# A change to a kernel

A Trainium2 kernel in raw Bass. Each change is traced through the code before it is run; then its result is given, and at the end why.

## The inputs

From the reference program:

~~~python
D_MODEL = 1024
BATCH = 1
SEQ = 512
DEPTH = 2
GRID_W = 64
CTX_LEN = 256
QBLK = 128
ROPE_THETA = 10000.0
EPS = 1e-6
POOL_GROUPS = 4
POOL_CH = 64
POOL_DIM = POOL_GROUPS * POOL_CH
POOL_WINDOWS = (2, 4, 8, 16)
HEAD_DIM = 64
GQA_HEADS = 12
GQA_KV_HEADS = 4
GQA_GROUP = GQA_HEADS // GQA_KV_HEADS
GQA_Q_DIM = GQA_HEADS * HEAD_DIM
GQA_KV_DIM = GQA_KV_HEADS * HEAD_DIM
L0_IN = POOL_DIM + GQA_Q_DIM + 2 * GQA_KV_DIM
L0_MIX = POOL_DIM + GQA_Q_DIM
MLA_HEADS = 8
MLA_NOPE = 64
MLA_ROPE = 32
MLA_QK = MLA_NOPE + MLA_ROPE
MLA_V = 64
MLA_Q_LORA = 384
MLA_KV_LORA = 256
NA_HEADS = 8
NA_HEAD_DIM = 64
NA_DIM = NA_HEADS * NA_HEAD_DIM
NA_ROWS = 8
NA_COLS = 16
L1_IN = MLA_Q_LORA + MLA_KV_LORA + MLA_ROPE + 3 * NA_DIM
L1_MIX = MLA_HEADS * MLA_V + NA_DIM
FFN_DIM = -(-8 * D_MODEL // (3 * 256)) * 256
DEPTH_2 = 1
N_HEADS = D_MODEL // HEAD_DIM
N_MOBA = N_HEADS // 4
N_FOX = (N_HEADS - N_MOBA) // 2
N_DIL = N_HEADS - N_MOBA - N_FOX
N_ALIBI = N_MOBA + N_DIL
def setup_inputs(seed=0):
    out = dict(first_inputs(seed))
    for name, value in second_inputs(seed + 1).items():
        if name != "x":
            out[name + "_2"] = value
    return out
def setup_inputs(seed=0):
    import zlib
    import numpy as np
    out = dict(_drawn_inputs(seed))
    spreads = {}
    factors = {'l0_norm_mix': 3.039,
     'l0_pool_scale': 3.076,
     'l0_q_gain': 8.0,
     'l0_k_gain': 8.0,
     'l1_norm_mix': 6.691,
     'l1_mla_q_a_gain': 8.0,
     'l1_mla_kv_a_gain': 4.081,
     'l1_mla_q_gain': 8.0,
     'l1_mla_k_gain': 8.0,
     'l1_na_q_gain': 8.0,
     'l1_na_k_gain': 8.0,
     'l1_na_rpb': 8.0,
     'attn_norm_2': 2.983,
     'q_gain_2': 6.324,
     'k_gain_2': 6.273,
     'out_gain_2': 37.494,
     'mlp_norm_2': 10.606}
    for name, (base, spread) in spreads.items():
        noise = np.random.default_rng([zlib.crc32(name.encode()), seed]).standard_normal(out[name].shape)
        drawn = base * np.exp(spread * noise) if base else spread * noise
        out[name] = jnp.asarray(drawn.astype(out[name].dtype))
    for name, factor in factors.items():
        out[name] = (out[name] * factor).astype(out[name].dtype)
    return out
~~~

## The kernel

This version passes the check below. Parts that the changes do not touch are left out, as marked.

~~~python
from contextlib import ExitStack
import numpy as np
import concourse.bass as bass
from concourse import mybir
ALU = mybir.AluOpType
ACT = mybir.ActivationFunctionType
F32 = mybir.dt.float32
F32R = mybir.dt.float32r
AX_X = mybir.AxisListType.X
P = 128
D = 1024
KD = D // P
# ... lines 13 to 32 left out
def shape_tables():
    p = np.arange(P)
    same64 = (p[:, None] // HD == p[None, :] // HD)
    mats = np.zeros((P, 7, P), np.float32)
# ... lines 37 to 62 left out
    for g, w in enumerate(POOL_W):
        for lo_t, n in ((0, TX), (TX, TC)):
            t = np.arange(n)
            cnt = np.clip(t - w // 2 + w, 0, n) - np.clip(t - w // 2, 0, n)
# ... lines 67 to 90 left out
def build(nc, A, out):
    with ExitStack() as ctx:
        def sb(name, shape, dt=F32):
            return ctx.enter_context(nc.sbuf_tensor(name, shape, dt))
        def sem(name):
            return ctx.enter_context(nc.semaphore(name))
# ... lines 97 to 111 left out
        mats = sb("mats", [P, 6, P])
# ... lines 113 to 117 left out
        cs = sb("cs", [P, KD, 32])
# ... lines 119 to 127 left out
        G = [ctx.enter_context(nc.psum_tensor(f"G{i}", [P, 1024], F32)) for i in range(4)]
# ... lines 129 to 133 left out
        af, bf = plain_a[:], plain_b[:]
        def part(base, at, *dims):
            n = int(np.prod(dims))
            v = base[:, at:at + n]
            if len(dims) == 1:
                return v
            return v.rearrange("p (a b) -> p a b", a=dims[0])
        ident, ones_d, blk64, ones_q, ones_kv, rot64 = (mats[:, i, :] for i in range(6))
        halves = vrow[:, 0, :]
        q0T, k0T = part(bf, 0, 6, T), part(bf, 6 * T, 2, T)
        PB = 8 * T
        UPW = 8 + TX + 8 + 8 + TC + 8
        upad, ptmp = part(bf, PB, 2, UPW), part(bf, PB + 2 * UPW, 2, UPW)
        dT = part(bf, PB + 4 * UPW, 2, T)
        nrm0, rsm0 = part(bf, PB + 2 * T, T), part(bf, PB + 3 * T, 6, P)
        v0 = part(vreg, 0, 6, GKV * HD)
        nqT, nkT = part(bf, 0, 4, TX), part(bf, 4 * TX, 4, T)
        nv = part(bf, 5120, 6, NAH * HD)
        ckvn, cqn = part(bf, 8192, 2, T), part(bf, 9728, 3, TX)
        mqT, mkT = part(af, 0, MH, TX), part(af, MH * TX, MH, T)
        o1 = part(af, 10240, 4, TX)
        mvx, mvc = part(bf, 10240, 4, 512), part(vreg, 0, 2, 512)
        tab_a, tab_b = part(af, 4096, 4, 768), part(af, 0, 4, 512)
        namask, rpb_rows = ssq[:], arow[:].rearrange("p a b -> p (a b)").rearrange("p (a b) -> p a b", a=4)
        ot12, nrm2 = rope, vreg[:, 1024:1024 + TX]
        craw = part(vreg, 0, 3, TX)
        krbuf = ssq
        invb, invt = ssq[:, 0:TX], stat[:, 2, 0:16]
        krr, krsq = part(ssq, 0, 6, MROPE), part(ssq, 192, 6, MROPE)
        krt = [part(ssq, 384 + 128 * i, 4, MROPE) for i in range(2)]
        krb, krs = ssq[:, 640:646], ssq[:, 648:654]
        tcos, tsin = (part(rope[:, 0, :], 128 * i, 4, MROPE) for i in range(2))
        rgain = [rope[:, 0, 256 + MROPE * i:256 + MROPE * i + MROPE] for i in range(2)]
        cosg = [part(rope[:, 1, :], 256 * i, 4, MROPE) for i in range(2)]
        sing = [part(rope[:, 1, :], 256 * i + 128, 4, MROPE) for i in range(2)]
        wkv1 = rt[:].rearrange("p a b -> p (a b)")
        kvraw = part(bf, 5120, 2, T)
        q2T, k2T, v2 = part(bf, 0, 8, TX), part(bf, 4096, 8, TX), part(bf, 8192, 4, D)
        ot3 = part(af, 0, 2, TX)
        foxtab = af[:, 1024:1024 + 7680].rearrange("p (a b c) -> p a b c", a=3, b=2)
        slopetab = [rt, part(af, 8704, 2, TX)]
        band0, sel = part(af, 9728, TX), part(af, 10240, N_FOX, P)
        diag3, ssg3 = part(af, 11008, TX), part(af, 11520, TX)
# ... lines 177 to 182 left out
        nrm3 = part(bf, 4096, KD, TX)
        fhi = big_b[:, 0:4096].rearrange("p (k t) -> p k t", k=KD)
        flo = big_b[:, 4096:8192].rearrange("p (k t) -> p k t", k=KD)
        gsig = part(vreg, 0, 3, TX)
# ... lines 187 to 193 stand in the diff
            def __init__(self, tiles):
                self.tiles = tiles
            def __getitem__(self, at):
                return self.tiles[at[1]][:, at[2]]
# ... lines 198 to 224 left out
        plan = {}
        cnt = {"r": 0, "u": 0, "g": 0, "a": 0}
# ... lines 227 to 229 left out
        def use_ring(n_dmas=1):
            r = cnt["r"]
            cnt["r"] += 1
            before = ring_total[r - RING] if r >= RING else 0
            ring_total.append(before + 16 * n_dmas)
            return r
        def plan_unit(key, split=True, n_dmas=1, r=None):
# ... lines 237 to 239 left out
            if split:
                u = cnt["u"]
                cnt["u"] += 1
                unit_ring.append(r)
            plan[key] = (u, r, cnt["g"])
            cnt["g"] += 1
        def plan_aux(key, group=None):
            if group is None:
                group = cnt["g"]
                cnt["g"] += 1
            plan[key] = (cnt["a"], group)
            cnt["a"] += 1
            return group
        def plan_ada(l, i):
            for q in range(4):
                plan_unit(("ada", l, i, q), split=False)
                if q:
                    cnt["g"] -= 1
                    plan["ada", l, i, q] = plan["ada", l, i, q][:2] + (cnt["g"] - 1,)
# ... lines 259 to 262 left out
        for i in (1, 2):
            for q in range(4):
                plan["ada", 0, i, q] = (None, None, cnt["g"])
            cnt["g"] += 1
# ... lines 267 to 277 left out
        def plan_inputs(st, units, vts, sums, two=(), ada=(), deferred=None):
            seq = []
            open_group = None
            early = None
            for n in range(len(units) + 2):
                if n < len(units):
                    plan_unit((st, "U", n), True, 2 if n in two else 1, early)
                    early = None
                    seq.append(("U", n))
                if n == 1 and deferred is not None:
                    plan_aux(("spread", deferred), plan_aux(("norm", deferred)))
# ... lines 289 to 295 stand in the diff
                if n - 1 in vts:
                    plan_aux((st, "V", n - 1))
                    seq.append(("V", n - 1))
                if n - 1 in sums:
                    open_group = plan_aux((st, "S", n - 1), None if sums[n - 1]["start"] else open_group)
                    seq.append(("S", n - 1))
                if n - 2 in sums and sums[n - 2]["rope"]:
                    plan_aux((st, "R", n - 2))
                    seq.append(("R", n - 2))
            plan[st, "seq"] = seq
# ... lines 306 to 327 left out
        LAST_GAIN = (0, 3)
        ADA_IN0 = [LAST_GAIN, None] + [(0, 4 + i) for i in range(8)]
        ADA_WOUT0 = [(1, i) for i in range(7)]
        ADA_DOWN0 = [None] + [(1, 7 + i) for i in range(5)]
        plan_inputs("in0", L0_COLS, L0_V, S0, two=L0_Q, ada=ADA_IN0)
        plan_aux(("pool", 0))
        plan_aux(("pool", 1))
        def plan_square(key, ada=()):
            early = None
            n_dmas = 5 if key == ("wout", 0) else 1
            for m in range(KD):
                plan_unit(key + (m,), n_dmas=n_dmas, r=early)
                early = None
                if 0 < m <= len(ada) and ada[m - 1]:
                    plan_aux(("adaT",) + ada[m - 1])
                if m < len(ada) and ada[m]:
                    early = use_ring(n_dmas)
                    plan_ada(*ada[m])
# ... lines 346 to 460 left out
        class Pairs:
            def __init__(self, st, units, per, lag, banks, wide, spread):
# ... lines 463 to 469 left out
                for un in units:
# ... lines 471 to 474 left out
                    for g in range(len(groups)):
                        if g % 3 == 1:
                            n_dve += 1
                            self.by.append(("ptd", n_dve))
                        else:
                            n_act += 1
                            self.by.append(("pta", n_act))
                    self.act.append(n_act)
                    self.dve.append(n_dve)
                self.base.append(len(self.by))
# ... lines 485 to 489 left out
            def bank(self, key):
                b = self.use[key] % 2
                return G[3][:, 512 * b:512 * b + 512]
            def scores(self, n, h):
                b = 512 * (n % 2) if self.banks == 2 else 0
                return G[h][:, b:b + self.units[n]["w"]]
# ... lines 496 to 549 left out
            if 3 <= n < PA3.n + 3:
                PA3.take(("pv", n - 3))
        PH = {}
        def stage_sems(st, *names):
            for n in names:
# ... lines 555 to 561 stand in the diff
        stage_sems("norm5", "inv")
        stage_sems("latent", "hi", "lo")
        stage_sems("lat", "wkv", "cos", "gain", "table", "krsq", "step", "square", "ss", "std", "tok", "vcopy")
        stage_sems("att2", "rpb0", "rpb1", "mask", "table")
        stage_sems("fin", "x", "copy", "out")
# ... lines 567 to 587 left out
        stage_sems("att3", "slope", "foxtab", "cumrow", "foxrow", "rowfree", "square", "added", "gsum", "gcopy", "gstd",
# ... lines 589 to 593 left out
        def when(what, count):
            return PH[what], count + BASE.get(what, 0)
        def product_of(key, j=0):
            u, r, _ = plan[key]
            if r is None:
                return PH["set", "staged"], key[2]
# ... lines 600 to 609 left out
            eng.sem_inc(gfree[group_of(key) % 4], 1)
        def ps(key, n=T, rows=P):
            return G[group_of(key) % 4][0:rows, 0:n]
        block = ctx.enter_context(nc.Block())
        @block.sync
# ... lines 615 to 621 stand in the diff
                r = plan["ada", l, i, q][1]
                if r >= RING:
                    sp.wait_ge(raw_free[r % RING], r // RING)
                sp.dma_start(raw[:, r % RING].rearrange("p (a b) c -> p a (b c)", a=2),
                             w[:, 2 * q:2 * q + 2, 512 * i:512 * i + 512]).then_inc(landed[r % RING], 16)
            with nc.allow_non_contiguous_dma(reason="small vectors"):
                def rows_of(name, width=P):
                    return A[name].rearrange("(a p) -> a p", p=width)
                two = lambda name, w: A[name].rearrange("a (b p) -> (a b) p", p=w)
                sp.dma_start(ident, A["mats"][:, 0]).then_inc(PH["set", "cond"], 16)
                sp.wait_ge(*when(("set", "zero"), 1))
                for key, src in (("c", two("c", P)), ("c_ctx", rows_of("c_ctx"))):
                    sp.dma_start(vrow[VC[key]:VC[key] + KD, 1, :], src).then_inc(PH["set", "cond"], 16)
                for q in range(RING):
                    load_ada(0, 0, q)
                sp.dma_start(ones_d, A["mats"][:, 1]).then_inc(PH["set", "ones"], 16)
                for q in range(4):
                    load_staged(1, q)
                at = 0
                for name in ("l0_ada_b", "l0_norm_mix", "l0_norm_ffn", "l1_ada_b", "l1_norm_mix", "l1_norm_ffn"):
                    n = A[name].shape[0] // P
                    sp.dma_start(vrow[at:at + n, 0, :], rows_of(name)).then_inc(PH["set", "rows"], 16)
                    at += n
                for key, src in (("an2", two("attn_norm_2", P)),
# ... lines 646 to 648 left out
                                 ("q2", A["q_gain_2"].rearrange("a (b c) d -> (a b) (c d)", c=2)),
                                 ("k2", A["k_gain_2"].rearrange("a (b c) d -> (a b) (c d)", c=2))):
                    n = src.shape[0]
                    sp.dma_start(vrow[VC[key]:VC[key] + n, 1, :], src).then_inc(PH["set", "rows"], 16)
                for key, name in (("q0", "l0_q_gain"), ("k0", "l0_k_gain"), ("nq", "l1_na_q_gain"), ("nk", "l1_na_k_gain")):
                    for i in range(2):
                        sp.dma_start(vrow[VC[key]:VC[key] + 1, 1, HD * i:HD * i + HD],
                                     A[name].rearrange("(a p) -> a p", a=1)).then_inc(PH["set", "rows"], 16)
                for key, name in (("mq", "l1_mla_q_gain"), ("mk", "l1_mla_k_gain")):
                    sp.dma_start(vrow[VC[key]:VC[key] + 1, 1, 0:HD],
# ... lines 659 to 665 stand in the diff
                if r >= RING:
                    sp.wait_ge(raw_free[r % RING], r // RING + j)
                at = 0
                for src, width in blocks:
                    ins = sp.dma_start(raw[:, r % RING, 0:rows, at:at + width], src)
                    ins.then_inc(landed[r % RING], 16)
                    at += width
            def ada(l, i):
                for q in range(4):
                    load_ada(l, i, q)
# ... lines 676 to 684 stand in the diff
                def tile(m):
                    if key == ("wout", 0):
                        paired_rows(m)
                        return
                    load(plan[key + (m,)][1], [(w[:, :, P * m:P * m + P], P)], rows=rows)
                for m in range(KD):
                    if not (0 < m <= len(ada_groups) and ada_groups[m - 1]):
                        tile(m)
                    if m < len(ada_groups) and ada_groups[m]:
                        tile(m + 1)
                        ada(*ada_groups[m])
            def paired_rows(m):
                r = plan["wout", 0, m][1]
                cols = slice(P * m, P * m + P)
                heads = A["l0_w_out"][POOL_ROWS:, :].rearrange("(g h j p) n -> h p g j n", g=2, h=2, j=3)
                if r >= RING:
                    sp.wait_ge(raw_free[r % RING], r // RING)
                sp.dma_start(raw[:, r % RING, 0:2, :], columns("l0_w_out")[:, 0:2, cols]).then_inc(landed[r % RING], 16)
                for h in range(2):
                    for g in range(2):
                        sp.dma_start(raw[HD * h:HD * h + HD, r % RING, 2 + 3 * g:5 + 3 * g, :],
                                     heads[h][:, g, :, cols]).then_inc(landed[r % RING], 16)
            def relative_rows(t):
                with nc.allow_non_contiguous_dma(reason="small table"):
                    for head in (2 * t, 2 * t + 1):
                        for r in range(TX // GRID):
                            src = bass.AP(pad_dram.tensor, (head * 15 + 7 - r) * 47, [[1, 16], [47, 8], [1, 32]])
                            sp.dma_start(rpb_rows[16 * r:16 * r + 16, head % 4].rearrange("p (a b) -> p a b", a=8),
                                         src).then_inc(PH["att2", f"rpb{t % 2}"], 16)
            def square_matrix(name, l):
                w = columns(name) if len(A[name].shape) == 2 else A[name].rearrange("a (k p) n -> p (a k) n", p=P)
                r0 = plan["wout", l, 0][1]
                with sp.Fori(0, 2) as j:
                    for b in range(4):
                        load(r0 + b, [(w[:, :, bass.ds((j * 4 + b) * P, P)], P)], j)
            def ffn(l, ups, down, chunks):
                for c, (f0, nf) in enumerate(chunks):
                    r0 = plan["up", l, c, 0][1]
                    per = 4 // len(ups)
                    with sp.Fori(0, nf // per) as j:
# ... lines 725 to 731 left out
                    with sp.Fori(0, 2) as j:
# ... lines 733 to 738 left out
            sp.wait_ge(*when(("in0", "rotated"), 8))
            sp.dma_start(wkv1, wkv[:, 1, :]).then_inc(PH["lat", "wkv"], 16)
            inputs("in1", "l1_w_in", L1_COLS)
            for i, (w, width) in enumerate(((wq[:, 0], 768), (wq[:, 1], 768), (wq[:, 2], 768), (wkv[:, 0], 1024))):
                r = LATW[i]
                sp.wait_ge(raw_free[r % RING], r // RING)
                sp.dma_start(raw[:, r % RING].rearrange("p a b -> p (a b)")[:, 0:width],
# ... lines 746 to 748 left out
            for t in (2, 3):
                sp.wait_ge(*when(("att2", "table"), 2 * (t - 1)))
# ... lines 751 to 755 left out
            up2 = A["w_up_2"].rearrange("a (k p) n -> p (a k) n", p=P)
            down2 = A["w_down_2"].rearrange("a (k p) n -> p (a k) n", p=P)
            ffn(2, [up2], down2, FF2_CHUNKS)
            for t in range(4):
                sp.wait_ge(*when(("fin", "copy"), t + 1))
                sp.dma_start(out[0, P * t:P * t + P, :], ostage[:, t, :]).then_inc(PH["fin", "out"], 16)
            sp.wait_ge(*when(("fin", "out"), 64))
        @block.gpsimd
        def _(pool):
            pool.memset(vrow[:, 1, :], 0.0).then_inc(PH["set", "zero"], 1)
            pool.memset(cs[:], 0.0).then_inc(PH["set", "cszero"], 1)
# ... lines 767 to 769 left out
            with nc.allow_non_contiguous_dma(reason="small table"):
                pool.dma_start(zrow[0:NAH * 15, :], A["l1_na_rpb"].rearrange("h r c -> (h r) c")).then_inc(PH["set", "padrow"], 16)
            pool.wait_ge(*when(("set", "padrow"), 16))
            pool.tensor_copy(zpad[0:NAH * 15, 8:39], zrow[0:NAH * 15, ::-1]).then_inc(PH["set", "pad"], 1)
# ... lines 774 to 939 left out
        def _(act):
# ... lines 941 to 954 left out
            def ada(l, i):
                act.wait_ge(*product_of(("ada", l, i, 3)))
                turn = i + 12 * l
                if turn >= 2:
                    act.wait_ge(*auxiliary(("adaT", (turn - 2) // 12, (turn - 2) % 12)))
                key = ("ada", l, i, 3)
                release(act.activation(arow[:, turn % 2, :], G[group_of(key) % 4][:, 0:512], ACT.Copy), key)
# ... lines 962 to 1191 left out
            def ffn(l, chunks, ranges, last_i):
# ... lines 1193 to 1195 left out
                for c, (f0, nf) in enumerate(chunks):
# ... lines 1197 to 1200 left out
                    def gated_turn(j):
                        for b in range(4):
# ... lines 1203 to 1205 left out
                            if b % 2 == 0:
# ... lines 1207 to 1209 left out
                                act.activation(qr[:, b // 2, 0:n], G[g][:, 0:n], ACT.Silu).then_inc(PH[sems, "act"], 1)
# ... lines 1211 to 1246 left out
                    for m in range(KD):
# ... lines 1248 to 1251 left out
                        if l == 0 and last and m < len(ADA_DOWN0) and ADA_DOWN0[m]:
                            ada(*ADA_DOWN0[m])
# ... lines 1254 to 1258 left out
            act.dma_start(xtok[:, 0:4, :], A["x"].rearrange("a (t p) d -> p (a t) d", p=P)).then_inc(PH["set", "xload"], 16)
            act.dma_start(xtok[:, 4:6, :], A["ctx"].rearrange("a (t p) d -> p (a t) d", p=P)).then_inc(PH["set", "cload"], 16)
            act.wait_ge(*auxiliary("cond"))
            act.wait_ge(*when(("set", "cszero"), 1))
            act.activation(cs[:, :, 0], ps("cond")[:, 0:KD], ACT.Silu)
            act.activation(cs[:, :, 1], ps("cond")[:, KD:2 * KD], ACT.Silu).then_inc(PH["set", "silu"], 1)
# ... lines 1265 to 1270 left out
            for t in range(6):
                if t == 4:
                    act.wait_ge(*when(("set", "cload"), 16))
                ins = act.activation(bf[:, D * t:D * t + D], xtok[:, t, :], ACT.Square, accum_out=stat[:, 2, t:t + 1])
# ... lines 1275 to 1278 left out
            ada(0, 0)
            ada(0, 1)
# ... lines 1281 to 1285 left out
                act.sem_inc(PH["set", "xact"], 1)
            act.wait_ge(*auxiliary("vec"))
            act.dma_start(halves[0:12], A["mats"][0:12, 6]).then_inc(PH["set", "halves"], 16)
            ada(0, 2)
# ... lines 1290 to 1300 left out
            ada(*LAST_GAIN)
# ... lines 1302 to 1304 left out
            with nc.allow_non_contiguous_dma(reason="small vectors"):
                act.dma_start(rope[:], A["rope"][:, 0:2]).then_inc(PH["set", "tables"], 16)
                act.dma_start(dT, A["icnt"]).then_inc(PH["set", "icnt"], 16)
                act.dma_start(bfox[:], A["b_forget_2"].rearrange("a b -> b a")).then_inc(PH["set", "b"], 16)
                act.wait_ge(*when(("set", "poolz"), 1))
                for g in range(4):
                    o = HD * (g % 2)
                    act.dma_start(poolw[o:o + HD, g // 2, o:o + HD], A["l0_pool_w"][g]).then_inc(PH["set", "poolw"], 16)
            def pool_tile(i):
                def f(key):
                    g = ps(key)
                    act.activation(upad[:, i, 8:8 + TX], g[:, 0:TX], ACT.Copy)
                    ins = act.activation(upad[:, i, 24 + TX:24 + T], g[:, TX:T], ACT.Copy)
                    release(ins, key)
                return f
            inputs("in0", S0, L0_V, 12, {n: pool_tile(i) for i, n in enumerate(L0_POOL)}, ada_groups=ADA_IN0)
            for i in range(2):
                key = ("pool", i)
# ... lines 1323 to 1329 left out
            act.dma_start(rope[:, 0, 0:256], A["tokrope"]).then_inc(PH["lat", "cos"], 16)
            for i, name in enumerate(("l1_mla_q_gain", "l1_mla_k_gain")):
                act.dma_start(rgain[i], bass.AP(A[name].tensor, HD, [[0, P], [1, MROPE]])).then_inc(PH["lat", "gain"], 16)
# ... lines 1333 to 1341 left out
            act.dma_start(namask, A["namask"].rearrange("p a b -> p (a b)")).then_inc(PH["att2", "mask"], 16)
# ... lines 1343 to 1347 left out
            act.dma_start(band12[:], A["band"][:, 1:3, 0:TX]).then_inc(PH["set", "band"], 16)
# ... lines 1349 to 1367 left out
            act.dma_start(band0, A["band"][:, 0, 0:TX]).then_inc(PH["set", "tri"], 16)
            act.dma_start(sel[0:N_FOX], A["sel"]).then_inc(PH["set", "tri"], 16)
            act.dma_start(tri, A["band"][:, 3, 3 * P:4 * P]).then_inc(PH["set", "tri"], 16)
# ... lines 1371 to 1374 left out
        def _(pe):
            def take_group(g):
                if g >= 4:
                    pe.wait_ge(gfree[g % 4], g // 4)
            def unit(key, rhi, rlo, ranges, k_tiles=KD, j=0, h_ready=None, between={}):
# ... lines 1380 to 1383 left out
                for k in range(k_tiles):
                    if h_ready is not None:
                        pe.wait_ge(*when(h_ready[:2], k + 1 + (h_ready[2] if len(h_ready) > 2 else 0)))
                    for t0, w in ranges:
                        o = G[g % 4][:, t0:t0 + w]
# ... lines 1389 to 1395 left out
            def first_units(keys, ranges_of, h_ready, rhs=(hhi, hlo), order=range(KD), after=0, between={}):
                for key in keys:
                    _, r, g = plan[key]
                    pe.wait_ge(raw_free[r % RING], r // RING + 1)
                    take_group(g)
                steps = [(at, i) for at in range(KD - 2) for i in range(len(keys))]
                steps += [(at, i) for i in range(len(keys)) for at in range(KD - 2, KD)]
                for at, i in steps:
# ... lines 1404 to 1406 left out
                    for t0, w in ranges_of(i):
                        o = G[g % 4][:, t0:t0 + w]
# ... lines 1409 to 1415 left out
            def ada(l, i):
                g = plan["ada", l, i, 0][2]
                take_group(g)
                for q in range(4):
                    r = plan["ada", l, i, q][1]
                    pe.wait_ge(landed[r % RING], ring_total[r])
                    w = raw[:, r % RING].rearrange("p (a b) c -> p a (b c)", a=2)
                    for k in range(2):
                        cg = 2 * (q % 2) + k
# ... lines 1425 to 1430 stand in the diff
                key = ("ada", l, i, 3)
                pe.wait_ge(gfree[group_of(key) % 4], group_of(key) // 4 + 1)
                pe.wait_ge(*when(("set", "adasel"), 1))
                take_group(g)
                for b in range(4):
                    mm = pe.matmul(G[g % 4][:, 2 * b:2 * b + 2], arow[:, turn % 2, P * b:P * b + P], adasel[:],
                                   start=True, stop=True)
                aux(mm)
            def latent_rows():
# ... lines 1440 to 1443 left out
                for n in range(LAT + 2):
                    if n < LAT:
                        a, g = plan["lat", "rows", n]
                        take_group(g)
# ... lines 1448 to 1451 left out
                        for k, w in enumerate(weights):
                            for t0 in range(0, width, 512):
                                t1 = min(t0 + 512, width)
                                mm = pe.matmul(G[g % 4][:, t0:t1], x[:, k], w[:, t0:t1], start=k == 0,
                                               stop=k == len(weights) - 1)
                        aux(mm)
                    if n >= 2:
                        a, g = plan["lat", "turn", n - 2]
                        take_group(g)
                        pe.wait_ge(*when(("lat", "tok"), n - 1))
                        for h in range(MH):
                            mm = pe.transpose(G[g % 4][0:MQK, P * h:P * h + P], tokens_of(n - 2)[:, h], ident)
                        aux(mm)
            def latent_key_rows():
                a, g = plan["lat", "kr"]
                take_group(g)
                pe.wait_ge(*when(("in1", "kr"), 1))
                for t in range(6):
                    mm = pe.transpose(G[g % 4][:, MROPE * t:MROPE * t + MROPE], krbuf[HD:MQK, P * t:P * t + P],
# ... lines 1471 to 1474 left out
            def norm(i, n):
                a, g = plan["norm", i]
                pe.wait_ge(*when((f"res{i}", "ssq"), KD))
                take_group(g)
                for t in range(n // P):
                    mm = pe.matmul(G[g % 4][:, t:t + 1], ssq[:, P * t:P * t + P], ones_d[:, 0:1], start=True, stop=True)
                aux(mm)
                a, g = plan["spread", i]
                take_group(g)
                pe.wait_ge(*when((f"norm{i}", "diag"), 1))
                for t0 in range(0, n, 512):
                    w = min(512, n - t0)
                    mm = pe.matmul(G[g % 4][:, t0:t0 + w], ones_d, rsb[:, 0, t0:t0 + w], start=True, stop=True)
                aux(mm)
            def mean_squares(i):
                a, g = plan["norm", i]
                pe.wait_ge(*when((f"res{i}", "ssq"), KD))
                take_group(g)
                for t in range(4):
                    mm = pe.matmul(G[g % 4][:, t:t + 1], ssq[:, P * t:P * t + P], ones_d[:, 0:1], start=True, stop=True)
                aux(mm)
            def spread_roots(i):
                a, g = plan["spread", i]
                pe.wait_ge(*when((f"norm{i}", "diag"), 1))
                aux(pe.matmul(G[g % 4][:, 0:TX], ones_d, rsb[:, 0, 0:TX], start=True, stop=True))
            def late_norm(i):
                return {2: lambda: mean_squares(i), KD - 1: lambda: spread_roots(i)}
            def inputs(st, sums, vts, rhs, n_units, ranges_of, h_ready=None, deferred=None):
                vs = sorted(vts)
                for op, n in plan[st, "seq"]:
                    if op in ("A", "AT"):
                        if n != LAST_GAIN:
                            (ada if op == "A" else ada_turn)(*n)
                        continue
                    if op == "U":
                        if deferred is not None and n < 2:
# ... lines 1511 to 1517 stand in the diff
                        continue
                    a, g = plan[st, op, n]
                    if op == "V":
                        i = vs.index(n)
                        pe.wait_ge(*when((st, "vcopy"), i + 1))
                        take_group(g)
                        tiles = 4 if st == "in2" else 6
                        for t in range(tiles):
                            mm = pe.transpose(G[g % 4][:, P * t:P * t + P], tmp[:, i % 2, P * t:P * t + P], ident)
                    elif op == "S":
                        it = sums[n]
                        pe.wait_ge(*when((st, "square"), it["s"] + 1))
                        if it["start"]:
                            take_group(g)
                        for t0 in range(0, it["n"], 512):
                            w = min(512, it["n"] - t0)
                            mm = pe.matmul(G[g % 4][:, t0:t0 + w], it["mat"], sq[:, it["s"] % 2, t0:t0 + w],
                                           start=it["start"], stop=it["stop"])
                    else:
                        it = sums[n]
                        pe.wait_ge(*when((st, "normed"), normed_before(sums, it["s"] + 1)))
                        take_group(g)
                        mm = pe.matmul(G[g % 4][:, 0:TX], rot64, it["dst"][:, 0:TX], start=True, stop=True)
# ... lines 1541 to 1561 left out
            def pair_turn(C, n, g):
# ... lines 1563 to 1569 left out
                for i, (h, j) in enumerate(C.groups[n][g]):
                    at = 512 * (u % 2) + P * i
                    mm = pe.transpose(G[2][:, at:at + P], C.probs(n, h)[:, P * j:P * j + P], ident)
# ... lines 1573 to 1659 left out
            def square(key, rhs, ranges, k_tiles=KD, ada_groups=(), first_ready=None):
                for m in range(KD):
                    unit(key + (m,), rhs[0], rhs[1], ranges, k_tiles=k_tiles, h_ready=first_ready if m == 0 else None)
                    if 0 < m <= len(ada_groups) and ada_groups[m - 1]:
                        ada_turn(*ada_groups[m - 1])
                    if m < len(ada_groups) and ada_groups[m]:
                        ada(*ada_groups[m])
            def wout(l, rhs, ranges):
                square(("wout", l), rhs, ranges, ada_groups=ADA_WOUT0 if l == 0 else ())
            def ffn(l, chunks, ranges, h_ready):
                per = 4 if l == 2 else 2
                tiles = 0
                for c, (f0, nf) in enumerate(chunks):
# ... lines 1673 to 1678 left out
                    elif c == 0:
# ... lines 1680 to 1696 left out
            aux(pe.transpose(G[g % 4][:, 0:2 * KD], vrow[0:2 * KD, 1, :], ident[0:2 * KD, 0:2 * KD]))
            pe.wait_ge(*when(("set", "silu"), 1))
            def turn_tokens(m):
                a, g = plan["xin", m]
                take_group(g)
# ... lines 1702 to 1717 stand in the diff
            for m in range(4):
                turn_tokens(m)
            ada_staged(1)
            for m in range(4, KD):
# ... lines 1722 to 1725 left out
            take_group(g)
            for t0, w in X_CTX:
                mm = pe.matmul(G[g % 4][:, t0:t0 + w], ones_d, rsb[:, 0, t0:t0 + w], start=True, stop=True)
# ... lines 1729 to 1731 left out
            take_group(g)
            pe.transpose(G[g % 4][:, 0:P], vrow[:, 0, :], ident)
            aux(pe.transpose(G[g % 4][:, P:P + VROWS2], vrow[0:VROWS2, 1, :], ident[0:VROWS2, 0:VROWS2]))
            ada_turn(0, 0)
            ada_staged(2)
            ada_turn(0, 1)
            ada_turn(0, 2)
# ... lines 1739 to 1741 left out
            for i in range(2):
                a, g = plan["pool", i]
                take_group(g)
                for t0, w in X_CTX:
                    mm = pe.matmul(G[g % 4][:, t0:t0 + w], poolw[:, i, :], dT[:, i, t0:t0 + w], start=True, stop=True)
# ... lines 1747 to 1789 left out
            for t in range(4):
                a, g = plan["xout", t]
                take_group(g)
# ... lines 1793 to 1796 left out
        def _(dve):
            dve_step = PH["set", "steps"]
            chain = [0]
            def mark(ins):
                chain[0] += 1
                return ins.then_inc(dve_step, 1)
# ... lines 1803 to 1941 left out
            def pair_copies(C, n):
                if 0 <= n < C.n and len(C.groups[n]) > 1:
# ... lines 1944 to 1948 left out
                    dve.tensor_copy(C.turned(n)[:, 512:512 + w],
                                    G[2][:, 512 * (u % 2):512 * (u % 2) + w]).then_inc(PH[C.st, "ptd"], 1)
# ... lines 1951 to 2146 left out
            def residual_tiles(keys, i, ranges, gate, ada_groups=()):
                n = sum(r[1] for r in ranges)
                for m in range(KD + 1):
                    if m < KD:
# ... lines 2151 to 2155 left out
                        if 0 < m <= len(ada_groups) and ada_groups[m - 1]:
                            ada_columns(*ada_groups[m - 1])
# ... lines 2158 to 2170 left out
            def ffn(l, chunks, ranges, gate, last_i):
# ... lines 2172 to 2174 left out
                for c, (f0, nf) in enumerate(chunks):
# ... lines 2176 to 2181 left out
                    def gated_turn(j):
                        for b in range(2):
# ... lines 2184 to 2189 left out
                            dve.tensor_tensor(sq[:, b, 0:n], G[gu][:, 0:n], qr[:, b, 0:n], ALU.mult).then_inc(PH[sems, "prod"], 1)
# ... lines 2191 to 2197 left out
                    def plain_turn(j):
                        for b in range(4):
# ... lines 2200 to 2202 left out
                            dve.scalar_tensor_tensor(out=qr[:, b % 2, 0:n], in0=G[g][:, 0:n], scalar=0.0, in1=invb,
# ... lines 2204 to 2225 left out
            mark(dve.memset(eps[:], EPS))
            dve.wait_ge(*when(("set", "cond"), 48))
            dve.tensor_reduce(adasel[:], ident.rearrange("p (a b) -> p b a", b=32)[:, 0:2, :], AX_X,
                              ALU.add).then_inc(PH["set", "adasel"], 1)
            dve.wait_ge(*when(("set", "cond"), 48))
# ... lines 2231 to 2237 stand in the diff
                dve.tensor_copy(xT[:, m, :], ps(key)).then_inc(PH["res0", "x"], 1)
                dve.wait_ge(*when(("res0", "x"), m + 1))
                free(dve, key)
            dve.wait_ge(*when(("norm0", "std"), 1))
# ... lines 2242 to 2252 left out
                dve.tensor_tensor(xn[:, m, :], xT[:, m, :], ps(key), ALU.mult).then_inc(PH["set", "xnorm"], 1)
# ... lines 2254 to 2257 left out
            dve.tensor_copy(vcol[:, 1, 0:VROWS2], ps("vec")[:, P:P + VROWS2]).then_inc(PH["set", "cols"], 1)
            dve.wait_ge(*when(("set", "cols"), 1))
# ... lines 2260 to 2279 left out
                    dve.wait_ge(*when(("norm0", "hi"), k + 1))
                    dve.tensor_tensor(hlo[:, k, :], tmp[:, k % 2, :], hhi[:, k, :].bitcast(F32),
                                      ALU.subtract).then_inc(PH["norm0", "h"], 1)
            first_gain(2)
# ... lines 2284 to 2289 stand in the diff
            for c0, w, d in scaled:
                ins = mark(dve.tensor_scalar(vcol[:, 1, c0:c0 + w], vcol[:, 1, c0:c0 + w], float(d) ** -0.5, None, ALU.mult))
            dve.wait_ge(dve_step, chain[0])
            dve.sem_inc(PH["set", "cols"], 1)
# ... lines 2294 to 2340 left out
            def scaled_unit(n):
# ... lines 2342 to 2345 left out
                elif n == 24:
# ... lines 2347 to 2361 left out
            for t in range(4):
                dve.wait_ge(*auxiliary(("xout", t)))
                dve.tensor_copy(ostage[:, t, :], G[group_of(("xout", t)) % 4][:]).then_inc(PH["fin", "copy"], 1)
# ... lines 2365 to 2390 left out
~~~

## The check

Each version is built for the chip and then run in the instruction-level simulator with its race detector on. The run must end, and the outputs must be finite and agree with the reference within bounds. A version can fail by a data race, a semaphore race, a deadlock, NaN or inf, wrong values, a read of memory that it has not written, or a refusal by the build. The simulator fills memory that was never written with NaN and refuses most reads of bytes that still belong to an earlier tile. The race detector takes semaphore waits and drains, with what follows from them, as order. Queue order serves between TensorE's matmuls and transposes, except in the row-tile case below; on another engine it does not order a compute instruction's write after an earlier compute instruction's read, whatever the distance. It also counts as data races, when nothing orders them, two engines on one PSUM bank and 32-partition quadrant, reads included; two matmuls from different row tiles of one tiling mode into one bank and quadrant; and two Pool instructions in which different Q7 cores both read or both write the same 16 partitions, the cores being counted from each operand's start partition. A wait on an engine's compute instruction covers its earlier compute instructions. Most reads of SBUF or PSUM bytes last written under another tensor's name are refused, padding included.

## Change 1, to the kernel above

~~~diff
--- before.py
+++ after.py
@@ -187,7 +187,10 @@
         cum = rope[:, 0, :]
         lsig = rope[:, 1, :]
         xtok, xn = part(af, 0, 6, D), part(bf, 0, KD, T)
-        staged = {1: part(af, 6144, KD, 512), 2: part(bf, 8192, KD, 512)}
+        def staged(i, q):
+            if i == 3:
+                return part(bf if q < 2 else af, (6144 if q < 2 else 10240) + 1024 * (q % 2), 2, 512)
+            return part(af, 6144 + 1024 * q, 2, 512) if i == 1 else part(bf, 8192 + 1024 * q, 2, 512)
         ostage = part(af, 0, 4, D)
         zpad, zrow = part(bf, 0, 47), part(bf, 128, 31)
         class Tiles:
@@ -289,7 +292,12 @@
                 if 0 < n <= len(ada) and ada[n - 1]:
                     plan_aux(("adaT",) + ada[n - 1])
                     seq.append(("AT", ada[n - 1]))
-                if n < len(ada) and ada[n]:
+                if n < len(ada) and ada[n] == LAST_GAIN:
+                    for q in range(4):
+                        plan[("ada",) + LAST_GAIN + (q,)] = (None, None, cnt["g"])
+                    cnt["g"] += 1
+                    seq.append(("A", LAST_GAIN))
+                elif n < len(ada) and ada[n]:
                     early = use_ring(2 if n + 1 in two else 1)
                     plan_ada(*ada[n])
                     seq.append(("A", ada[n]))
@@ -555,7 +563,7 @@
                 PH[st, n] = sem(f"{st}_{n}")
         stage_sems("set", "xact", "gain", "rest", "xnorm", "cload", "ones", "staged", "cond", "tables", "zero", "rows", "cols", "xload", "padrow", "pad", "poolw", "poolz",
                    "silu", "b", "icnt", "band", "steps", "mats", "cszero", "adasel", "halves", "tri")
-        stage_sems("staged", *[f"{i}{q}" for i in (1, 2) for q in range(4)])
+        stage_sems("staged", *[f"{i}{q}" for i in (1, 2, 3) for q in range(4)])
         stage_sems("in0", "pooling", "pooled", "pooly", "pooldone")
         stage_sems("in1", "kr")
         stage_sems("in2", "fg", "cum", "evac", "gate")
@@ -615,7 +623,7 @@
         def _(sp):
             def load_staged(i, q):
                 w = A["l0_ada_w"].rearrange("(k p) n -> p k n", p=P)
-                sp.dma_start(staged[i][:, 2 * q:2 * q + 2, :],
+                sp.dma_start(staged(i, q),
                              w[:, 2 * q:2 * q + 2, 512 * i:512 * i + 512]).then_inc(PH["staged", f"{i}{q}"], 16)
             def load_ada(l, i, q):
                 w = A[f"l{l}_ada_w"].rearrange("(k p) n -> p k n", p=P)
@@ -659,7 +667,6 @@
                                  A[name].rearrange("(a p) -> a p", a=1)[:, 0:HD]).then_inc(PH["set", "rows"], 16)
                 for q in range(4):
                     load_staged(2, q)
-                sp.dma_start(mats[:, 2:6], A["mats"][:, 2:6]).then_inc(PH["set", "mats"], 16)
             def columns(name):
                 return A[name].rearrange("(k p) n -> p k n", p=P)
             def load(r, blocks, j=0, rows=KD):
@@ -676,9 +683,13 @@
             def inputs(st, name, cols, ada_groups=()):
                 w = columns(name) if len(A[name].shape) == 2 else A[name].rearrange("a (k p) n -> p (a k) n", p=P)
                 for n in range(len(cols)):
-                    if n == 0 or n > len(ada_groups) or not ada_groups[n - 1]:
+                    if n == 0 or n > len(ada_groups) or ada_groups[n - 1] in (None, LAST_GAIN):
                         load(plan[st, "U", n][1], [(w[:, :, c:c + m], m) for c, m in cols[n]])
-                    if n < len(ada_groups) and ada_groups[n]:
+                    if st == "in0" and n == 1:
+                        for q in range(4):
+                            load_staged(3, q)
+                        sp.dma_start(mats[:, 2:6], A["mats"][:, 2:6]).then_inc(PH["set", "mats"], 16)
+                    if n < len(ada_groups) and ada_groups[n] not in (None, LAST_GAIN):
                         load(plan[st, "U", n + 1][1], [(w[:, :, c:c + m], m) for c, m in cols[n + 1]])
                         ada(*ada_groups[n])
             def square_with_ada(key, w, rows, ada_groups):
@@ -1425,6 +1436,16 @@
                         mm = pe.matmul(G[g % 4][32 * cg:32 * cg + 32, 0:512], cs[:, 2 * q + k, :], w[:, k],
                                        start=q < 2, stop=q >= 2)
                     mm.then_inc(raw_free[r % RING], 1)
+            def ada_staged(i):
+                g = plan["ada", 0, i, 0][2]
+                take_group(g)
+                for q in range(4):
+                    pe.wait_ge(PH["staged", f"{i}{q}"], 16)
+                    for k in range(2):
+                        cg = 2 * (q % 2) + k
+                        mm = pe.matmul(G[g % 4][32 * cg:32 * cg + 32, 0:512], cs[:, 2 * q + k, :], staged(i, q)[:, k],
+                                       start=q < 2, stop=q >= 2)
+                mm.then_inc(PH["set", "staged"], 1)
             def ada_turn(l, i):
                 a, g = plan["adaT", l, i]
                 turn = i + 12 * l
@@ -1511,7 +1532,7 @@
                             unit((st, "U", n), rhs[0], rhs[1], ranges_of(n), h_ready=h_ready if n == 0 else None,
                                  between=late_norm(deferred) if n else {})
                         elif n == 0:
-                            late = {1: lambda: ada(*LAST_GAIN), 2: lambda: ada_turn(*LAST_GAIN)} if st == "in0" else {}
+                            late = {1: lambda: ada_staged(3), 2: lambda: ada_turn(*LAST_GAIN)} if st == "in0" else {}
                             first_units([(st, "U", 0), (st, "U", 1)], ranges_of, h_ready, between=late)
                         elif n > 1:
                             unit((st, "U", n), rhs[0], rhs[1], ranges_of(n))
@@ -1702,16 +1723,6 @@
                 for t in range(6):
                     mm = pe.transpose(G[g % 4][:, P * t:P * t + P], xtok[:, t, P * m:P * m + P], ident)
                 aux(mm)
-            def ada_staged(i):
-                g = plan["ada", 0, i, 0][2]
-                take_group(g)
-                for q in range(4):
-                    pe.wait_ge(PH["staged", f"{i}{q}"], 16)
-                    for k in range(2):
-                        cg = 2 * (q % 2) + k
-                        mm = pe.matmul(G[g % 4][32 * cg:32 * cg + 32, 0:512], cs[:, 2 * q + k, :], staged[i][:, 2 * q + k],
-                                       start=q < 2, stop=q >= 2)
-                mm.then_inc(PH["set", "staged"], 1)
             ada(0, 0)
             pe.wait_ge(*when(("set", "xload"), 16))
             pe.wait_ge(*when(("set", "cload"), 16))
@@ -2231,7 +2242,6 @@
             mark(dve.tensor_reduce(qmask[:], ident[0:12, 0:12].rearrange("p (a b) -> p a b", b=2), AX_X, ALU.add))
             mark(dve.memset(zero8[:], 0.0))
             mark(dve.memset(stat[:], 0.0))
-            mark(dve.memset(upad[:], 0.0))
             for m in range(4):
                 key = ("xin", m)
                 dve.wait_ge(*auxiliary(key))
@@ -2284,6 +2294,8 @@
             first_norm(0)
             first_gain(3)
             first_norm(4)
+            dve.wait_ge(PH["set", "staged"], 3)
+            mark(dve.memset(upad[:], 0.0))
             mark(dve.memset(vcol[HD:MQK, 1, VC["mq"]:VC["mk"] + 1], 1.0))
             dve.wait_ge(dve_step, chain[0])
             scaled = ((VC["q2"], 8, HD), (VC["q0"], 1, HD), (VC["nq"], 1, HD), (VC["mq"], 1, MQK))
~~~

### Trace

1. Hunks in order.
   - `staged` becomes a function of (i, q). Image 3 lies at bf 6144..8191 (q 0,1) and af 10240..12287 (q 2,3).
   - The plan gives LAST_GAIN = (0,3) ring `None` and one group.
   - Four semaphores `30`..`33` are added.
   - `load_staged` uses the function.
   - The `mats[:, 2:6]` DMA moves behind unit 1 of in0, together with four staged loads.
   - The `inputs` load conditions on SP treat LAST_GAIN like None.
   - `ada_staged` moves ahead and indexes `staged(i, q)[:, k]`.
   - `late[1]` calls `ada_staged(3)`.
   - The DVE memset of `upad` moves from the start to after `first_norm(4)`, behind `staged >= 3`.

2. Addresses. For i = 1, q = 0..3 the views start at af 6144, 7168, 8192, 9216, each 2 x 512. The old `staged[1][:, 2*q+k]` began at 6144 + 1024q + 512k, so the bytes are the same. For i = 2 the base is bf 8192, again the same. For i = 3, `o1` = part(af, 10240, 4, 512) and `mvx` = part(bf, 10240, 4, 512) already reach 12288, so no access leaves its tensor. Each DMA moves [128, 2, 512] on both sides, source columns 1536..2047, as `load_ada(0, 3, q)` did.

3. Does anything else hold those bytes when SP writes them? xtok is af 0..6143 and staged 1 is af 6144..10239, so af 10240 up is clear of both. In bf, the ACT squares fill `bf[:, D*t:D*t+D]` for t = 0..5, ending at 6143. xn is 8 x 768 = 6144, ending at 6143. staged 2 starts at 8192. Among the overlapping names are upad (6144..7743), ptmp (7744..9343) and nrm0 (7680..8447). The early memset of upad would have raced the DMA, and it is removed. ptmp and nrm0 belong to pooling and attention, after in0's pool products. PE completes those after `ada_staged(3)`. Before `first_norm(4)`, which writes `hlo` there, the printed early code has no other writer.

4. Ring plan, in0. Rings 0..3 go to ada(0,0). At n = 0, U0 takes r = 4 and LAST_GAIN takes no ring; `early` stays None. At n = 1, U1 should take r = 5; the branch that turns None into `use_ring` is in left-out lines 237 to 239, and U0 goes through the same one. `ada[1]` is None. At n = 2, U2 takes 6 and then `early` = 7 for U3, followed by ada(0,4) at 8..11.
   SP: n = 0 loads U0. n = 1 sees LAST_GAIN and loads U1, then the staged loads and mats. n = 2 sees None and loads U2, then `ada_groups[2]` loads U3 and ada(0,4). n = 3 is skipped. Order and plan agree. The last entry (n = 9) preloads unit 10, n = 10 skips it, and n = 11 loads normally. in1 and in2 pass no ada groups here, and `n > len(ada_groups)` short-circuits.

5. Later rings all drop by 4. `for q in range(RING): load_ada(0, 0, q)` covers the four q of one group, so RING is 4 and every slot r % 4 is unchanged while r // 4 falls by one. The lost `raw_free` and landed increments are those of ada(0,3) alone, one use per slot. `ring_total` is rebuilt by the same function. The counts stay in step, in the Fori loops as well.

6. Groups. The old `plan_ada` netted one group; the new code does `cnt["g"] += 1` once. U0, A, U1, AT keep g, g+1, g+2, g+3. All four q of the key exist, so `plan["ada", 0, i, 0][2]` and ACT's `product_of(("ada", 0, 3, 3))` resolve. The latter yields (staged, key[2]) = (staged, 3). PE increments `staged` in the order 1, 2, 3, all from one engine, so no other increment can meet that wait.

7. PE operands. `staged(3, q)[:, k]` is [128, 512] fp32 in SBUF, and the output is 32 partitions at 32*cg in one bank, as in images 1 and 2. cg = 0,1 for q = 0, then 2,3 for q = 1, both with start. q = 2,3 return to 0..3 with start false. Each quadrant's bits are cleared once and then accumulated, as the Trainium skill's PSUM page describes zero regions per bank and quadrant. Each read waits for its own semaphore to reach 16, one DMA per semaphore, which is the full count the DMA page requires.

8. Can the new waits form a cycle? SP reaches `load_staged(3, q)` after U0 and U1, which wait for `raw_free[0] >= 1` and `raw_free[1] >= 1`. PE's early ada(0,0) gives both. So neither the staged loads nor mats depend on in0 compute. DVE runs `first_norm(0)`, then `first_gain(3)`, which needs the LAST_GAIN turn. That turn follows `ada_staged(3)` on PE and ACT's copy. By the time DVE meets `staged >= 3` it is already satisfied. PE at its `between` point 1 needs only early h tiles from `first_norm(0)`. No cycle.

9. mats. Who reads blk64, ones_q, rot64 or ones_kv before the DMA lands? Their uses are the S and R steps, behind the units; ident and ones_d have their own DMAs and semaphores. The `mats` semaphore keeps its single increment of 16. Its waits are not printed, but a wait is independent of where SP issues the DMA, and by step 8 no place for it behind PE's `ada(0, 0)` closes a cycle.

10. upad memset against PE reads and the DMA. The wait at 3 follows PE's last matmul of image 3, which followed each DMA's wait, so both are ordered.
    Against ACT: `pool_tile` writes upad 8..519 and 536..791 after a unit product. U0's product needs all eight h tiles, whose last increment precedes the memset on DVE. That product therefore does not by itself order the memset. An order could come from `cols` at 2, incremented after `dve.wait_ge(dve_step, chain[0])`, which covers the memset, or from DVE's work on in0 if L0_POOL is not first. L0_POOL, ACT's lines 1302 to 1304 and its `inputs` body are left out, so this stays open.

11. Step counter. The removed memset was the fifth `mark`, if no other mark is hidden before it. DVE's own waits use `chain[0]`, which adjusts. An engine waiting for a fixed `steps` value up to 4 (eps, qmask, zero8, stat) is untouched; a wait for 5 would shift. None is printed.

12. Zero pads. The memset still precedes any valid pool use and is fully drained by the dve_step wait. Values are unchanged, since ACT writes only the inner columns. If ACT wrote first, the tiles would be zeroed, which is the same open question as step 10.

13. Semaphores grow by four against the 256 on the core, of which some are reserved. The total cannot be formed from the printed lists.

14. Weighing. Plan, rings, groups, staged bytes and waits all agree. The riskiest new access is the late `upad` memset. `dve.wait_ge(PH["set", "staged"], 3)` closes its image side, and the step wait before the `cols` increment gives the other engines an order to take. Whether ACT takes it is unprinted; if it does not, a data race on upad is met first. The forecast is a pass, with that race as the main alternative.

Verdict before the run: it passes the check (chance of passing: 66 in 100).

### Result

The version failed with a data race.

~~~text
RaceCondition: Single-core race (core 0)
READ(mats) without proper synchronization with prior op WRITE(mats) that updates set_mats to 16, but this READ only waited on set_mats >= 0. The prior op is SDMA packets on HWDGE queue of SP (qSPDynamicHW) engines 0,1,2,3,4,5,6,7,8,9,10,11,12,13,14,15 (#46 on engine 0).
Prior Instruction I-103 :  SP DMACopy out=[dt.float32@mats_set+256:[[768, 128], [1, 512]]] in=[dt.float32@const_mats_dram_set+256:[[896, 128], [1, 512]]] queue=qSPDynamicHW mode=Copy oob_is_err=True cce_op=AluOpType.bypass single_packet=False ant_dge_precooked=True  update:S[set_mats]+=16
Current Instruction I-5321 :  PE Matmult wait:S[gfree1]>=5 out=[dt.float32@G1_set:[[1024, 128], [1, 512]]] in=[dt.float32@scr_set:[[6144, 128], [1, 512]], dt.float32@mats_set+256:[[768, 128], [1, 128]]] start_tensor_calc=True stop_tensor_calc=True tile_size=(128, 128) tile_position=(0, 0) 
~~~

## Trying a fix

The message sets PE matmul I-5321, which reads `mats_set+256`, against the SP DMA I-103. `mats` has 128 columns per matrix, so element 256 starts `blk64`; the 512 columns written are indices 2 to 5. The `gfree1` >= 5 wait covers only the bank. The other operand in `scr_set` is likely `sq`, so this is likely the first S step of in0. Its printed waits are `square` and the bank; nothing up to it covers `set_mats`. Before the change the DMA stood ahead of all in0 loads; likely later SP completions supplied the order. The hunk in `inputs` on SP puts it behind units 0 and 1 and image 3, so their arrival no longer helps. PE must wait for the full 16 before its first S matmul. Waiting there keeps the later DMA and delays no unit; R steps follow on PE.

~~~diff
--- before.py
+++ after.py
@@ -1548,4 +1548,6 @@
                     elif op == "S":
                         it = sums[n]
+                        if st == "in0":
+                            pe.wait_ge(*when(("set", "mats"), 16))
                         pe.wait_ge(*when((st, "square"), it["s"] + 1))
                         if it["start"]:
~~~

The wait takes the DMA's single increment of 16 before `blk64` is read, and PE's later uses of all four matrices follow it. SP issues that DMA after units 0 and 1, whose slots the early `ada(0, 0)` frees, so no cycle arises; group and ring counts stay. The late `upad` memset against ACT's pool copies remains the main risk, since ACT's order rests on left-out lines. A hidden reader of `mats` before the first S step is less likely. Chance of passing: 77 in 100.

The patched version failed with a data race.

~~~text
RaceCondition: Single-core race (core 0)
WRITE(plain_b_50) without proper synchronization with prior op WRITE(plain_b_50) which is DVE instruction #52, but this WRITE is only synchronized with DVE instructions through #51.
Prior Instruction I-16621 : DVE Memset wait:S[set_staged]>=3 out=[dt.float32@plain_b_50_set+6144:[[12288, 128], [1, 1600]]] mode=Const constant=0  update:S[set_steps]++1
Current Instruction I-1961 : ACT Activation wait:S[unit_done]>=3 out=[dt.float32@plain_b_50_set+6152:[[12288, 128], [1, 512]]] in=[dt.float32@G2_set:[[1024, 128], [1, 512]], 0, 1, 0] func=ActivationFunctionType.Copy 
~~~

### A second try, on top of the first

The run no longer stops at the `mats` race; a second fault, which the first hid, now shows. ACT's I-1961 is the first copy in `pool_tile`: it starts at `plain_b` element 6152, which is 6144 + 8, and waits only for `unit_done` >= 3. I-16621 is the `upad` memset, 1600 columns from 6144 and DVE instruction #52; ACT is ordered only through #51. The change moved that memset from the head of DVE's code to behind `first_norm(4)`, so the earlier DVE results on which ACT waits no longer cover it. Moving it back would race the image 3 loads in the same bytes. ACT therefore needs a completion signal of the memset itself before both copies. A new semaphore is surer than `cols`, which may have increments in left-out lines.

~~~diff
--- before.py
+++ after.py
@@ -563,5 +563,5 @@
                 PH[st, n] = sem(f"{st}_{n}")
         stage_sems("set", "xact", "gain", "rest", "xnorm", "cload", "ones", "staged", "cond", "tables", "zero", "rows", "cols", "xload", "padrow", "pad", "poolw", "poolz",
-                   "silu", "b", "icnt", "band", "steps", "mats", "cszero", "adasel", "halves", "tri")
+                   "silu", "b", "icnt", "band", "steps", "mats", "cszero", "adasel", "halves", "tri", "padzero")
         stage_sems("staged", *[f"{i}{q}" for i in (1, 2, 3) for q in range(4)])
         stage_sems("in0", "pooling", "pooled", "pooly", "pooldone")
@@ -1325,4 +1325,5 @@
                 def f(key):
                     g = ps(key)
+                    act.wait_ge(*when(("set", "padzero"), 1))
                     act.activation(upad[:, i, 8:8 + TX], g[:, 0:TX], ACT.Copy)
                     ins = act.activation(upad[:, i, 24 + TX:24 + T], g[:, TX:T], ACT.Copy)
@@ -2299,4 +2300,6 @@
             dve.wait_ge(PH["set", "staged"], 3)
             mark(dve.memset(upad[:], 0.0))
+            dve.wait_ge(dve_step, chain[0])
+            dve.sem_inc(PH["set", "padzero"], 1)
             mark(dve.memset(vcol[HD:MQK, 1, VC["mq"]:VC["mk"] + 1], 1.0))
             dve.wait_ge(dve_step, chain[0])
~~~

DVE raises `padzero` only after its step count covers the memset, and ACT's copies come behind that, so both the write order and the zero pads hold. DVE gets there from the norm and LAST_GAIN work, whose ACT part stands before in0, so no cycle shows. The memset keeps its `mark`, so step counts stay. Risks are one more semaphore and another reader in left-out lines that relied on the old order of `mats` or `upad`. Chance of passing: 80 in 100.

The patched version passed the check.

The pass confirms both waits together. The `padzero` part, not tested alone, cures the second race: `padzero` rises only after the memset is complete. The patched version was not run on a chip.

## Why change 1 failed

Two rules decide the case. From the first message: a read must be ordered behind the DMA that writes its bytes. No edit removed a wait on `mats`; position had protected the read. In `first_units` PE waits on `raw_free`, a count given only after the unit's load has landed (the code that gives it is left out). The Trainium skill's DMA page says that a semaphore increment lands only after every earlier write from that SDMA engine, across its queues, and these [128, ...] transfers use all 16 engines. After the change the next covering load is U2, which PE meets after S of unit 0.

From the second: two engines that write the same bytes need an order between them. Before the change the memset came ahead of the DVE results that lead to ACT's copy; afterwards it followed them.

A chip could be harmed too: nothing ordered the `mats` landing before the read, and only the full 16 means that the data has landed. The failing version was not run on a chip.

The trace in hindsight. Step 9 went wrong. It says "Its waits are not printed, but a wait is independent of where SP issues the DMA", which assumes that a wait on `mats` exists on PE. Absence of a cycle was then taken as proof of order. Listing seq as U0, A, U1, AT, S0, U2 would have shown S0 with no later landed load in between.

Step 14's "waits all agree" falls with it. The doubt about `upad` in steps 10 and 12 was fair, and the second run bore it out: ACT did not take the order that the step wait offered. Step 12's first sentence, that the memset "still precedes any valid pool use", is false for the same reason: nothing ordered it before ACT's copy. Step 14 expected that race to be met first, but the `mats` race hid it. With two orders resting on unprinted waits, 66 in 100 was high. The ring, group and address counts in steps 2 to 6 hold.

To carry over. When a DMA is moved later on its issuing queue, find for each reader the wait that covers it, including a wait on a later DMA's semaphore, and check that this cover still comes after the new place and before the first read. Do the same for a memset moved later on its engine, against each other engine that touches its bytes.
